# A change to a kernel

A Trainium2 kernel in Tile. Each change is traced through the code before it is run; then its result is given, and at the end why.

## The inputs

From the reference program:

~~~python
D_MODEL = 1024
BATCH = 1
SEQ = 512
DEPTH = 1
DEC_BATCH = 1
DEC_SEQ = 64
PAST_LEN = 128
CHUNK = 64
Q_BLOCK = 128
ROPE_THETA = 10000.0
NORM_EPS = 1e-6
NEG_INF = -1e30
MIX_WIDTH = D_MODEL
DIFF_HEADS = 4
DIFF_HEAD_DIM = 64
DIFF_WIDTH = DIFF_HEADS * 2 * DIFF_HEAD_DIM
MLA_HEADS = 4
MLA_Q_LORA = 256
MLA_KV_LORA = 128
MLA_NOPE = 128
MLA_ROPE = 64
MLA_V = 128
MLA_WIDTH = MLA_HEADS * MLA_V
MLA_SCALE = (MLA_NOPE + MLA_ROPE) ** -0.5
OFF_DQ = 0
OFF_DK = OFF_DQ + DIFF_WIDTH
OFF_DV = OFF_DK + DIFF_WIDTH
OFF_CQ = OFF_DV + DIFF_WIDTH
OFF_CKV = OFF_CQ + MLA_Q_LORA
OFF_KR = OFF_CKV + MLA_KV_LORA
IN_COLS = OFF_KR + MLA_ROPE
D_FF = 2816
CONV_W = 3
kernel_name = "hymba_diff_mla_convffn_stream_step"
_drawn_inputs = setup_inputs
def setup_inputs(seed: int = 0) -> dict:
    key = jax.random.key(seed)
    ks = jax.random.split(key, 32)
    f32 = jnp.float32
    def nrm(k, shape, scale=1.0):
        return jax.random.normal(k, shape, f32) * scale
    def gain(k, shape):
        return 1.0 + 0.05 * jax.random.normal(k, shape, f32)
    return {
        "x_prompt": nrm(ks[0], (BATCH, SEQ, D_MODEL)),
        "x_sample": nrm(ks[1], (DEC_BATCH, DEC_SEQ, D_MODEL)),
        "cache_diff_k": nrm(ks[2], (DEPTH, DEC_BATCH, PAST_LEN, DIFF_HEADS, 2, DIFF_HEAD_DIM)),
        "cache_diff_v": nrm(ks[3], (DEPTH, DEC_BATCH, PAST_LEN, DIFF_HEADS, 2 * DIFF_HEAD_DIM)),
        "cache_mla_ckv": nrm(ks[4], (DEPTH, DEC_BATCH, PAST_LEN, MLA_KV_LORA)),
        "cache_mla_krope": nrm(ks[5], (DEPTH, DEC_BATCH, PAST_LEN, MLA_ROPE)),
        "state_conv": nrm(ks[6], (DEPTH, DEC_BATCH, CONV_W - 1, D_FF)),
        "g_attn": gain(ks[7], (DEPTH, D_MODEL)),
        "w_in": nrm(ks[8], (DEPTH, D_MODEL, IN_COLS), D_MODEL ** -0.5),
        "lambda_q1": nrm(ks[9], (DEPTH, DIFF_HEAD_DIM), 0.1),
        "lambda_k1": nrm(ks[10], (DEPTH, DIFF_HEAD_DIM), 0.1),
        "lambda_q2": nrm(ks[11], (DEPTH, DIFF_HEAD_DIM), 0.1),
        "lambda_k2": nrm(ks[12], (DEPTH, DIFF_HEAD_DIM), 0.1),
        "g_diff_sub": gain(ks[13], (DEPTH, 2 * DIFF_HEAD_DIM)),
        "g_q_lora": gain(ks[14], (DEPTH, MLA_Q_LORA)),
        "w_q_b": nrm(ks[15], (DEPTH, MLA_Q_LORA, MLA_HEADS * (MLA_NOPE + MLA_ROPE)), MLA_Q_LORA ** -0.5),
        "g_kv_lora": gain(ks[16], (DEPTH, MLA_KV_LORA)),
        "w_kv_b": nrm(ks[17], (DEPTH, MLA_KV_LORA, MLA_HEADS * (MLA_NOPE + MLA_V)), MLA_KV_LORA ** -0.5),
        "w_out": nrm(ks[18], (DEPTH, MIX_WIDTH, D_MODEL), MIX_WIDTH ** -0.5),
        "g_ffn": gain(ks[19], (DEPTH, D_MODEL)),
        "w_up": nrm(ks[20], (DEPTH, D_MODEL, 2 * D_FF), D_MODEL ** -0.5),
        "w_conv": nrm(ks[21], (DEPTH, CONV_W, D_FF), CONV_W ** -0.5),
        "b_conv": nrm(ks[22], (DEPTH, D_FF), 0.01),
        "w_down": nrm(ks[23], (DEPTH, D_FF, D_MODEL), D_FF ** -0.5),
        "g_final": gain(ks[24], (D_MODEL,)),
    }
def setup_inputs(seed=0):
    import zlib
    import numpy as np
    out = dict(_drawn_inputs(seed))
    spreads = {}
    factors = {'lambda_q1': 18.539,
     'lambda_k1': 36.357,
     'g_q_lora': 8.0,
     'b_conv': 8.0,
     'lambda_q2': 8.0,
     'lambda_k2': 8.0}
    for name, (base, spread) in spreads.items():
        noise = np.random.default_rng([zlib.crc32(name.encode()), seed]).standard_normal(out[name].shape)
        drawn = base * np.exp(spread * noise) if base else spread * noise
        out[name] = __import__('jax').numpy.asarray(drawn.astype(out[name].dtype))
    for name, factor in factors.items():
        out[name] = (out[name] * factor).astype(out[name].dtype)
    return out
~~~

## The kernel

This version passes the check below.

~~~python
import math
from contextlib import ExitStack
import numpy as np
import concourse.bacc as bacc
import concourse.bass as bass
import concourse.tile as tile
from concourse import mybir
from concourse._compat import with_exitstack
from concourse.bass_utils import run_bass_kernel_spmd
F32 = mybir.dt.float32
F32R = mybir.dt.float32r
AF = mybir.ActivationFunctionType
ALU = mybir.AluOpType
AX = mybir.AxisListType
P = 128
D = 1024
KD = D // P
SEQ = 512
DEC = 64
PAST = 128
T = SEQ + DEC
TK = SEQ + PAST + DEC
HEADS = 4
DFF = 2816
NJ = DFF // P
CHUNK = 64
EPS = 1e-6
NEG = -1e30
LAM0 = 0.8 - 0.6 * math.exp(0.0)
MSCALE = 192.0 ** -0.5
DSCALE = 64.0 ** -0.5
GRP = ((0, 256), (256, 320))
SEGS = (4, 4, 4, 3, 3, 4)
V_GA, V_GF, V_GO = 0, 8, 16
V_GQ, V_GKV, V_GS = 24, 26, 27
V_CW, V_CB, V_ST = 28, 94, 116
V_LAM = 160
V_N = 160 + 256
@with_exitstack
def stream_step(ctx: ExitStack, tc: tile.TileContext, i, o):
    nc = tc.nc
    sb = ctx.enter_context(tc.tile_pool(name="sb", bufs=1))
    ps = ctx.enter_context(tc.tile_pool(name="ps", bufs=1, space=bass.MemoryType.PSUM))
    PS_BUFS = {"acc": 2, "S": 3, "T": 2, "O": 1}
    def psum(tag, name):
        return ps.tile([P, 512], F32, tag=tag, bufs=PS_BUFS[tag], name=name)
    def tmp(name, shape=(P, 580), tag="t", bufs=4, dt=F32):
        return sb.tile(list(shape), dt, tag=tag, bufs=bufs, name=name)
    def small(name, n, tag="sm"):
        return sb.tile([P, n], F32, tag=tag, bufs=16 if tag == "sm" else 8, name=name)
    def tt(out, a, b, op, eng=None):
        (eng or nc.vector).tensor_tensor(out=out, in0=a, in1=b, op=op)
    def stt(out, a, s, b, op0, op1):
        nc.vector.scalar_tensor_tensor(out=out, in0=a, scalar=s, in1=b, op0=op0, op1=op1)
    def split(hi, lo, src, eng=None):
        nc.scalar.copy(out=hi, in_=src)
        tt(lo, src, hi.bitcast(F32), ALU.subtract, eng)
    class Weights:
        def __init__(self, src, n, name):
            self.raw = sb.tile([P, 1024], F32, tag="wraw", bufs=3, name=name + "r")
            nc.sync.dma_start(out=self.raw[:, :n], in_=src)
            self.n = n
            self.name = name
            self.hi = self.lo = None
        def split(self, eng=None):
            n = self.n
            self.hi = sb.tile([P, 1024], F32R, tag="whi", bufs=4, name=self.name + "h")
            self.lo = sb.tile([P, 1024], F32R, tag="wlo", bufs=4, name=self.name + "l")
            split(self.hi[:, :n], self.lo[:, :n], self.raw[:, :n], eng)
            return self
    def mm3(out, w, wcols, x, xcols, k, first, last):
        wh, wl = w.hi[:, wcols], w.lo[:, wcols]
        xh, xl = x[0][k][:, xcols], x[1][k][:, xcols]
        nc.tensor.matmul(out, lhsT=wh, rhs=xh, start=first, stop=False)
        nc.tensor.matmul(out, lhsT=wh, rhs=xl, start=False, stop=False)
        nc.tensor.matmul(out, lhsT=wl, rhs=xh, start=False, stop=last)
    def gemm(out, w, woff, x, ks, xcols, m=P):
        for n, k in enumerate(ks):
            mm3(out, w, slice(woff + n * m, woff + (n + 1) * m), x, xcols, k,
                n == 0, n == len(ks) - 1)
    def quarters(name, dt=F32R):
        tiles = [sb.tile([P, 4, T], dt, tag="X", bufs=4, name=f"{name}{n}") for n in range(2)]
        return [tiles[k // 4][:, k % 4] for k in range(KD)], tiles
    vec = sb.tile([P, V_N], F32, tag="vec", name="vec")
    nc.sync.dma_start(out=vec, in_=i["vec"])
    ident = sb.tile([P, P], F32, tag="ident", name="ident")
    ones = sb.tile([P, P], F32, tag="ones", name="ones")
    mhalf = sb.tile([P, 1], F32, tag="mhalf", name="mhalf")
    nc.vector.memset(ones, 1.0)
    nc.vector.memset(mhalf, -0.5)
    def rsqrt_small(out, ms):
        tt(out, ms, mhalf[:ms.shape[0]].broadcast_to(list(ms.shape)), ALU.pow, nc.gpsimd)
    def norm_cols(sqs, cn, n, tag="acc", out=None):
        nt = (cn + P - 1) // P
        pc = psum(tag, "ncol")
        for t in range(nt):
            w = min(P, cn - t * P)
            for m, sq in enumerate(sqs):
                nc.tensor.matmul(pc[:w, t:t + 1], lhsT=sq[:, t * P:t * P + w], rhs=ones[:, 0:1],
                                 start=(m == 0), stop=(m == len(sqs) - 1))
        return norm_tail(pc, cn, n, out)
    def norm_tail(pc, cn, n, out=None):
        nt = (cn + P - 1) // P
        full = cn // P
        ms = small("ms", nt, "sn")
        if full < nt:
            nc.gpsimd.memset(ms[:, full:nt], 1.0)
            nc.vector.tensor_scalar(out=ms[:cn - full * P, full:nt], in0=pc[:cn - full * P, full:nt],
                                    scalar1=1.0 / n, scalar2=EPS, op0=ALU.mult, op1=ALU.add)
        nc.vector.tensor_scalar(out=ms[:, :full], in0=pc[:, :full], scalar1=1.0 / n, scalar2=EPS,
                                op0=ALU.mult, op1=ALU.add)
        rc = out if out is not None else small("rc", nt, "sn")
        rsqrt_small(rc[:, :nt], ms)
        return rc
    def spread(rc, c0, cn, tag="acc"):
        nt = (cn + P - 1) // P
        diag = tmp("diag", (P, 3, P), tag="ob", bufs=3)
        tt(diag[:, :nt, :], ident.unsqueeze(1).broadcast_to([P, nt, P]),
           rc[:, c0 // P:c0 // P + nt].unsqueeze(2).broadcast_to([P, nt, P]), ALU.mult)
        pb = psum(tag, "rbc")
        nc.tensor.matmul(pb[:, :cn], lhsT=ones, rhs=diag.rearrange("p a b -> p (a b)")[:, :cn],
                         start=True, stop=True)
        return pb
    warm = small("warm", 1)
    nc.scalar.activation(out=warm, in_=ones[:, 0:1], func=AF.Exp)
    (xh, xht), (xl, xlt) = quarters("xh"), quarters("xl")
    X = (xh, xl)
    xraw = sb.tile([P, KD, T], F32, tag="X3", name="xraw")
    w_k = []
    for k in range(KD):
        nc.sync.dma_start(out=xraw[:, k, :], in_=i["xT"][:, k, :])
        if k in (0, 3):
            w_k.append(Weights(i["w_in"][len(w_k)], 1024, f"wk{k}"))
    w_q = [Weights(i["w_in"][2], 1024, "wq0")]
    nc.sync.dma_start(out=ident, in_=i["ident"])
    sqt = sb.tile([P, KD, T], F32, tag="M", bufs=2, name="sqt")
    for k in range(KD):
        g = vec[:, V_GA + k:V_GA + k + 1]
        nc.scalar.activation(out=xh[k], in_=xraw[:, k, :], func=AF.Copy, scale=g)
        stt(xl[k], xraw[:, k, :], g, xh[k].bitcast(F32), ALU.mult, ALU.subtract)
        if k in (0, 3):
            w_k[k // 3].split()
        if k % 2 == 0:
            nc.scalar.activation(out=sqt[:, k, :], in_=xraw[:, k, :], func=AF.Square)
        else:
            tt(sqt[:, k, :], xraw[:, k, :], xraw[:, k, :], ALU.mult, nc.gpsimd)
            tt(sqt[:, k - 1, :], sqt[:, k - 1, :], sqt[:, k, :], ALU.add)
    cs = []
    for name in ("cos", "sin"):
        raw = tmp(name)
        nc.sync.dma_start(out=raw[:, :T], in_=i[name])
        cs.append(raw)
    w_q[0].split()
    w_q.append(Weights(i["w_in"][3], 1024, "wq1").split(nc.gpsimd))
    r_col = sb.tile([P, 5], F32, tag="rcol", name="r_col")
    norm_cols([sqt[:, k, :] for k in range(0, KD, 2)], T, D, "O", r_col)
    r_bc = sb.tile([P, T], F32, tag="r", name="r_bc")
    tabs = [tmp(name + "r", tag="rtab", bufs=2) for name in ("cos", "sin")]
    for c0, cn in GRP:
        pb = spread(r_col, c0, cn, "S")
        for n in range(2):
            tt(tabs[n][:, c0:c0 + cn], cs[n][:, c0:c0 + cn], pb[:, :cn], ALU.mult)
        nc.scalar.copy(out=r_bc[:, c0:c0 + cn], in_=pb[:, :cn])
    lv = vec[:, V_LAM:V_LAM + 256].rearrange("p (a b d) -> p a b d", a=2, b=2)
    lprod = tmp("lprod", (P, 2, 64), tag="rd", bufs=2)
    tt(lprod, lv[:, :, 0, :], lv[:, :, 1, :], ALU.mult)
    lsum = small("lsum", 2)
    nc.vector.tensor_reduce(out=lsum, in_=lprod, axis=AX.X, op=ALU.add)
    lexp = small("lexp", 2)
    nc.scalar.activation(out=lexp, in_=lsum, func=AF.Exp)
    nlam = sb.tile([P, 1], F32, tag="nlam", name="nlam")
    tt(nlam, lexp[:, 1:2], lexp[:, 0:1], ALU.subtract)
    nc.vector.tensor_scalar(out=nlam, in0=nlam, scalar1=-LAM0, scalar2=None, op0=ALU.add)
    gsub = sb.tile([P, 1], F32, tag="gsub", name="gsub")
    nc.vector.tensor_scalar(out=gsub, in0=vec[:, V_GS:V_GS + 1], scalar1=1.0 - LAM0, scalar2=None,
                            op0=ALU.mult)
    qkT = sb.tile([P, HEADS, T + TK], F32, tag="X3", name="qkT")
    qT = qkT[:, :, :T]
    kT = qkT[:, :, T:]
    vd = sb.tile([P, 6, 512], F32, tag="vd", name="vd")
    nc.sync.dma_start(out=kT[:, :, SEQ:SEQ + PAST], in_=i["c_dk"])
    nc.sync.dma_start(out=vd[:, 4, :], in_=i["c_dv"])
    def rope_evac(pa, c0, cn, ctab, stab, scale):
        out = []
        for tab in (ctab, stab):
            pr = tmp("pr", (P, 320), tag="rp", bufs=4)
            if scale is None:
                tt(pr[:, :cn], pa[:, :cn], tab[:, c0:c0 + cn], ALU.mult)
            else:
                stt(pr[:, :cn], pa[:, :cn], scale, tab[:, c0:c0 + cn], ALU.mult, ALU.mult)
            out.append(pr)
        return out
    def rope_pair(ws, x, ks, ctab, stab, stA, stB, scale, tags=("acc", "acc")):
        for g, (c0, cn) in enumerate(GRP):
            prods = []
            for n in range(2):
                acc = psum(tags[g], f"rp{n}")
                gemm(acc[:, :cn], ws[n], 0 if ws[0] is not ws[1] else n * len(ks) * P, x, ks,
                     slice(c0, c0 + cn))
                prods.append(rope_evac(acc, c0, cn, ctab, stab, scale))
            (ac, as_), (bc, bs) = prods
            tt(stA[:, c0:c0 + cn], ac[:, :cn], bs[:, :cn], ALU.subtract)
            tt(stB[:, c0:c0 + cn], bc[:, :cn], as_[:, :cn], ALU.add)
    def qk_pair(ws, pair, is_k, tags=("acc", "acc")):
        st = [tmp(f"st{n}") for n in range(2)]
        rope_pair(ws, X, range(KD), tabs[0], tabs[1], st[0], st[1], None if is_k else DSCALE, tags)
        for n in range(2):
            for hm in range(4):
                h, m = 2 * pair + hm // 2, hm % 2
                rows = slice(64 * m + 32 * n, 64 * m + 32 * n + 32)
                src = st[n][32 * hm:32 * hm + 32, :]
                if is_k:
                    nc.sync.dma_start(out=kT[rows, h, 0:SEQ], in_=src[:, 0:SEQ])
                    nc.sync.dma_start(out=kT[rows, h, SEQ + PAST:TK], in_=src[:, SEQ:T])
                else:
                    nc.sync.dma_start(out=qT[rows, h, :], in_=src[:, :T])
            if is_k:
                nc.sync.dma_start(out=o["kd"][2 * pair + n], in_=st[n][:, :T])
    def load_pair(idx):
        return [Weights(i["w_in"][idx + n], 1024, f"wi{idx + n}").split() for n in range(2)]
    qk_pair(w_k, 0, True, ("acc", "S"))
    qk_pair(w_q, 0, False, ("T", "acc"))
    lat = sb.tile([P, 2 * (2 * T + TK)], F32R, tag="M", bufs=2, name="lat")
    cq = lat[:, :4 * T].rearrange("p (s k t) -> p s k t", s=2, k=2)
    ckv = lat[:, 4 * T:].rearrange("p (s t) -> p s t", s=2)
    CQ = tuple([cq[:, n, k] for k in range(2)] for n in range(2))
    def latent(ws, n, gcol, outs, store):
        raws = []
        for w in ws:
            c = tmp("lc")
            for c0, cn in GRP:
                acc = psum("acc", "lacc")
                gemm(acc[:, :cn], w, 0, X, range(KD), slice(c0, c0 + cn))
                tt(c[:, c0:c0 + cn], acc[:, :cn], r_bc[:, c0:c0 + cn], ALU.mult)
            raws.append(c)
        for c0, cn in GRP:
            sqs = []
            for m, c in enumerate(raws):
                sq = tmp("lsq", (P, 320), tag="rp", bufs=4)
                nc.scalar.activation(out=sq[:, :cn], in_=c[:, c0:c0 + cn], func=AF.Square)
                sqs.append(sq)
            pb = spread(norm_cols(sqs, cn, n, "O"), 0, cn, "O")
            for m, c in enumerate(raws):
                stt(c[:, c0:c0 + cn], c[:, c0:c0 + cn], vec[:, gcol + m:gcol + m + 1], pb[:, :cn],
                    ALU.mult, ALU.mult)
        for m, c in enumerate(raws):
            for hi, lo, src in outs(m, c):
                split(hi, lo, src)
            if store is not None:
                nc.sync.dma_start(out=store, in_=c[:, :T])
    latent([Weights(i["w_in"][8 + n], 1024, f"wcq{n}").split() for n in range(2)], 256, V_GQ,
           lambda m, c: [(cq[:, 0, m, :], cq[:, 1, m, :], c[:, :T])], None)
    latent([Weights(i["w_in"][10], 1024, "wckv").split()], 128, V_GKV,
           lambda m, c: [(ckv[:, 0, 0:SEQ], ckv[:, 1, 0:SEQ], c[:, 0:SEQ]),
                         (ckv[:, 0, SEQ + PAST:TK], ckv[:, 1, SEQ + PAST:TK], c[:, SEQ:T])], o["ckv"])
    cc = tmp("cc", (P, P), tag="rd", bufs=2)
    nc.sync.dma_start(out=cc, in_=i["c_ckv"])
    split(ckv[:, 0, SEQ:SEQ + PAST], ckv[:, 1, SEQ:SEQ + PAST], cc)
    wv = [Weights(i["w_v"][n], 1024, f"wv{n}").split() for n in range(4)]
    xs = sb.tile([P, KD, P], F32R, tag="xs", name="xs")
    for n in range(2):
        nc.vector.tensor_copy(out=xs[:, 4 * n:4 * n + 4, 0:DEC], in_=xht[n][:, :, SEQ:T])
        nc.vector.tensor_copy(out=xs[:, 4 * n:4 * n + 4, DEC:P], in_=xlt[n][:, :, SEQ:T])
    for t in range(5):
        acc = psum("acc", "pv")
        for k in range(KD):
            wh = wv[k // 2].hi[:, (k % 2) * 512:(k % 2) * 512 + 512]
            wl = wv[k // 2].lo[:, (k % 2) * 512:(k % 2) * 512 + 512]
            a = xs[:, k, :] if t == 4 else xh[k][:, t * P:(t + 1) * P]
            nc.tensor.matmul(acc, lhsT=a, rhs=wh, start=(k == 0), stop=False)
            nc.tensor.matmul(acc, lhsT=a, rhs=wl, start=False, stop=(t == 4 and k == KD - 1))
            if t < 4:
                nc.tensor.matmul(acc, lhsT=xl[k][:, t * P:(t + 1) * P], rhs=wh, start=False,
                                 stop=(k == KD - 1))
        if t < 4:
            nc.scalar.activation(out=vd[:, t, :], in_=acc, func=AF.Copy, scale=r_col[:, t:t + 1])
        else:
            dst = vd[:DEC, 5, :]
            nc.scalar.copy(out=dst, in_=acc[DEC:P])
            tt(dst, dst, acc[:DEC], ALU.add)
            nc.scalar.activation(out=dst, in_=dst, func=AF.Copy, scale=r_col[:DEC, 4:5])
    nc.sync.dma_start(out=o["vp"], in_=vd[:, 0:4, :])
    nc.sync.dma_start(out=o["vs"], in_=vd[:DEC, 5, :])
    mixd = sb.tile([P, 2, HEADS, T], F32R, tag="M", bufs=2, name="mixd")
    def softmax(S, np_, nk, b, name):
        if b is not None:
            nc.vector.memset(S[0:64, nk - 64:nk], NEG)
        nmax = small("nmax", 1)
        nc.vector.tensor_reduce(out=nmax[:np_], in_=S[:np_, :nk], axis=AX.X, op=ALU.max, negate=True)
        p = sb.tile([P, 512], F32, tag="P", bufs=4, name=name)
        s = small("s", 1)
        nc.scalar.activation(out=p[:np_, :nk], in_=S[:np_, :nk], func=AF.Exp, bias=nmax[:np_],
                             accum_out=s[:np_])
        rs = small("rs", 1)
        nc.vector.reciprocal(out=rs[:np_], in_=s[:np_])
        return p, rs
    def transposed(a, nk, name):
        pt_ps = psum("T", "tp")
        pt = sb.tile([P, 512], F32, tag="PT", bufs=3, name=name)
        nb = (nk + P - 1) // P
        for n in range(nb):
            w = min(P, nk - n * P)
            nc.tensor.transpose(out=pt_ps[:w, n * P:n * P + P], in_=a[:, n * P:n * P + w],
                                identity=ident)
        full = nk // P * P
        nc.scalar.copy(out=pt[:, :full], in_=pt_ps[:, :full])
        if full < nk:
            nc.scalar.copy(out=pt[:nk - full, full:full + P], in_=pt_ps[:nk - full, full:full + P])
        return pt
    def diff_probs(score, nk, b):
        pr = []
        for m in range(2):
            S = psum("S", f"S{m}")
            score(S, m)
            pr.append(softmax(S, P, nk, b, f"p{m}"))
        (p0, r0), (p1, r1) = pr
        c1 = small("c1", 1)
        tt(c1, r1, nlam, ALU.mult)
        nc.vector.tensor_scalar(out=p0[:, :nk], in0=p0[:, :nk], scalar1=r0, scalar2=None, op0=ALU.mult)
        stt(p0[:, :nk], p1[:, :nk], c1, p0[:, :nk], ALU.mult, ALU.add)
        return transposed(p0, nk, "aT")
    def diff_block(h, b):
        nk = P * (b + 1)
        def score(S, m):
            nc.tensor.matmul(S[:, :nk], lhsT=qT[64 * m:64 * m + 64, h, b * P:(b + 1) * P],
                             rhs=kT[64 * m:64 * m + 64, h, 0:nk], start=True, stop=True)
        return diff_probs(score, nk, b)
    def diff_sample(pair):
        nk = PAST + DEC
        def score(S, m):
            for e in range(2):
                h = 2 * pair + e
                nc.tensor.matmul(S[64 * e:64 * e + 64, :nk], lhsT=qT[64 * m:64 * m + 64, h, SEQ:T],
                                 rhs=kT[64 * m:64 * m + 64, h, SEQ:TK], start=True, stop=True)
        return diff_probs(score, nk, None)
    def av_block(O, ocols, v, h, b, pt):
        for n in range(b + 1):
            nc.tensor.matmul(O[:, ocols], lhsT=v[:, n, h * P:(h + 1) * P], rhs=pt[:, n * P:(n + 1) * P],
                             start=(n == 0), stop=(n == b))
    def av_sample(O, ocols, v, h, pt):
        e = h % 2
        nc.tensor.matmul(O[:, ocols], lhsT=v[:, 4, h * P:(h + 1) * P], rhs=pt[:, 64 * e:64 * e + 64],
                         start=True, stop=False)
        nc.tensor.matmul(O[:, ocols], lhsT=v[:DEC, 5, h * P:(h + 1) * P],
                         rhs=pt[:DEC, P + 64 * e:P + 64 * e + 64], start=False, stop=True)
    def diff_norm(O, n, store):
        width = n * P
        ss = small("oss", n)
        for c in range(n):
            sq = tmp("osq", (P, P), tag="rd", bufs=2)
            nc.scalar.activation(out=sq, in_=O[:, c * P:(c + 1) * P], func=AF.Square,
                                 accum_out=ss[:, c:c + 1])
        ms = small("oms", n)
        nc.vector.tensor_scalar(out=ms, in0=ss, scalar1=1.0 / P, scalar2=EPS, op0=ALU.mult, op1=ALU.add)
        rn = small("orn", n)
        rsqrt_small(rn, ms)
        ob = sb.tile([P, 512], F32, tag="PT", bufs=3, name="ob")
        tt(ob[:, :width].rearrange("p (a b) -> p a b", b=P), O[:, :width].rearrange("p (a b) -> p a b", b=P),
           rn.unsqueeze(2).broadcast_to([P, n, P]), ALU.mult)
        ot = psum("T", "ot")
        for c in range(n):
            nc.tensor.transpose(out=ot[:, c * P:(c + 1) * P], in_=ob[:, c * P:(c + 1) * P], identity=ident)
        for hi, lo, cols in store:
            nc.scalar.activation(out=hi, in_=ot[:, cols], func=AF.Copy, scale=gsub)
            stt(lo, ot[:, cols], gsub, hi.bitcast(F32), ALU.mult, ALU.subtract)
    def av_tokens(O, orow, ocols, pts, n):
        for m, (lhsT, rhs) in enumerate(pts):
            nc.tensor.matmul(O[orow, ocols], lhsT=lhsT, rhs=rhs, start=(m == 0), stop=(m == n - 1))
    def diff_head(h):
        O = psum("O", "O")
        hc = slice(h * P, (h + 1) * P)
        for b in range(4):
            pt = diff_block(h, b)
            av_tokens(O, slice(0, P), slice(b * P, b * P + P),
                      [(pt[:, n * P:(n + 1) * P], vd[:, n, hc]) for n in range(b + 1)], b + 1)
        diff_norm(O, 4, [(mixd[:, 0, h, 0:SEQ], mixd[:, 1, h, 0:SEQ], slice(0, SEQ))])
    def diff_pair(pair):
        diff_head(2 * pair)
        diff_head(2 * pair + 1)
        pt = diff_sample(pair)
        O = psum("O", "Os")
        for e in range(2):
            h = 2 * pair + e
            hc = slice(h * P, (h + 1) * P)
            av_tokens(O, slice(64 * e, 64 * e + 64), slice(0, P),
                      [(pt[:, 64 * e:64 * e + 64], vd[:, 4, hc]),
                       (pt[:DEC, P + 64 * e:P + 64 * e + 64], vd[:DEC, 5, hc])], 2)
        diff_norm(O, 1, [(mixd[:, 0, 2 * pair + e, SEQ:T], mixd[:, 1, 2 * pair + e, SEQ:T],
                          slice(64 * e, 64 * e + 64)) for e in range(2)])
    diff_pair(0)
    qk_pair(load_pair(4), 1, True)
    qk_pair(load_pair(6), 1, False)
    wkr = Weights(i["w_kr"], 512, "wkr").split()
    krr = tmp("krr")
    for c0, cn in GRP:
        acc = psum("acc", "kracc")
        gemm(acc[:DEC, :cn], wkr, 0, X, range(KD), slice(c0, c0 + cn), m=DEC)
        nc.scalar.copy(out=krr[:DEC, c0:c0 + cn], in_=acc[:DEC, :cn])
    qn = sb.tile([P, HEADS, T], F32, tag="X", bufs=4, name="qn")
    qr = sb.tile([P, HEADS * T], F32R, tag="X", bufs=4, name="qr")
    qrp = qr[:, :HEADS * SEQ].rearrange("p (h t) -> p h t", h=HEADS)
    qrs = qr[:, HEADS * SEQ:]
    kr = sb.tile([P, 2, TK], F32R, tag="X", bufs=4, name="kr")
    knp = sb.tile([P, HEADS, SEQ], F32, tag="X", bufs=4, name="knp")
    kns = sb.tile([P, HEADS, PAST + DEC], F32, tag="kns", name="kns")
    krs = tmp("krs")
    nc.sync.dma_start(out=krs[0:32, :T], in_=krr[32:64, :T])
    nc.sync.dma_start(out=krs[32:64, :T], in_=krr[0:32, :T])
    ck, sk = tabs[0], tabs[1]
    kro = tmp("kro")
    tt(kro[:DEC, :T], krr[:DEC, :T], ck[:DEC, :T], ALU.mult)
    tt(krs[:DEC, :T], krs[:DEC, :T], sk[:DEC, :T], ALU.mult)
    tt(kro[0:32, :T], kro[0:32, :T], krs[0:32, :T], ALU.subtract)
    tt(kro[32:64, :T], kro[32:64, :T], krs[32:64, :T], ALU.add)
    nc.sync.dma_start(out=o["kr"], in_=kro[:DEC, :T])
    krd = tmp("krd", (P, TK), tag="krd", bufs=1)
    for e in range(2):
        rows = slice(64 * e, 64 * e + 64)
        nc.sync.dma_start(out=krd[rows, 0:SEQ], in_=kro[:DEC, 0:SEQ])
        nc.sync.dma_start(out=krd[rows, SEQ + PAST:TK], in_=kro[:DEC, SEQ:T])
        nc.sync.dma_start(out=krd[rows, SEQ:SEQ + PAST], in_=i["c_kr"])
    nc.scalar.copy(out=kr[:, 0, :], in_=krd)
    tt(kr[:DEC, 1, :], krd[:DEC], kr.bitcast(F32)[:DEC, 0, :], ALU.subtract)
    diff_pair(1)
    mtab = []
    for name in ("cos", "sin"):
        raw = tmp(name)
        nc.sync.dma_start(out=raw[:, :T], in_=i[name])
        mtab.append(raw)
    wr = Weights(i["w_qb"][:, 1024:], 512, "wqr").split()
    st = [tmp(f"qst{n}") for n in range(2)]
    rope_pair([wr, wr], CQ, range(2), mtab[0], mtab[1], st[0], st[1], MSCALE)
    for h in range(HEADS):
        qd = tmp("qd")
        for e in range(4):
            nc.sync.dma_start(out=qd[32 * e:32 * e + 32, :T], in_=st[e % 2][32 * h:32 * h + 32, :T])
        for dst, src in ((qrp[:, h, :], qd[:, :SEQ]), (qrs[:, h * DEC:(h + 1) * DEC], qd[:, SEQ:T])):
            nc.scalar.copy(out=dst, in_=src)
            tt(dst[DEC:P], src[DEC:P], dst.bitcast(F32)[DEC:P], ALU.subtract)
    wn = Weights(i["w_qb"][:, 0:1024], 1024, "wqn").split()
    for h in range(HEADS):
        for c0, cn in GRP:
            acc = psum("acc", "qnacc")
            gemm(acc[:, :cn], wn, h * 256, CQ, range(2), slice(c0, c0 + cn))
            nc.scalar.activation(out=qn[:, h, c0:c0 + cn], in_=acc[:, :cn], func=AF.Copy, scale=MSCALE)
    wkv = Weights(i["w_kvb"], 1024, "wkv").split()
    CK = ([ckv[:, 0]], [ckv[:, 1]])
    for h in range(HEADS):
        for c0, cn, dst in ((0, 256, knp), (256, 256, knp), (SEQ, PAST + DEC, kns)):
            acc = psum("acc", "knacc")
            gemm(acc[:, :cn], wkv, h * P, CK, range(1), slice(c0, c0 + cn))
            nc.scalar.copy(out=dst[:, h, c0 % SEQ:c0 % SEQ + cn], in_=acc[:, :cn])
    vm = sb.tile([P, 6, 512], F32, tag="vd", name="vm")
    for t in range(6):
        m = P if t < 5 else DEC
        a, b = ckv[:, 0, t * P:t * P + m], ckv[:, 1, t * P:t * P + m]
        acc = psum("acc", "vmacc")
        nc.tensor.matmul(acc[:m], lhsT=a, rhs=wkv.hi[:, 512:], start=True, stop=False)
        nc.tensor.matmul(acc[:m], lhsT=a, rhs=wkv.lo[:, 512:], start=False, stop=False)
        nc.tensor.matmul(acc[:m], lhsT=b, rhs=wkv.hi[:, 512:], start=False, stop=True)
        nc.scalar.copy(out=vm[:m, t, :], in_=acc[:m])
    mixm = sb.tile([P, 2, HEADS, T], F32R, tag="M", bufs=2, name="mixm")
    def mla_scores(S, h, b):
        nk = P * (b + 1)
        q = slice(b * P, b * P + P)
        nc.tensor.matmul(S[:, :nk], lhsT=qn[:, h, q], rhs=knp[:, h, :nk], start=True, stop=False)
        nc.tensor.matmul(S[:, :nk], lhsT=qrp[:, h, q], rhs=kr[:, 0, :nk], start=False, stop=False)
        nc.tensor.matmul(S[:, :nk], lhsT=qrp[:DEC, h, q], rhs=kr[:DEC, 1, :nk], start=False, stop=True)
    def mla_sample_scores(S, h):
        nk = PAST + DEC
        nc.tensor.matmul(S[:, :nk], lhsT=qrs[:, h * DEC:h * DEC + P], rhs=kr[:, 0, SEQ:TK], start=True, stop=False)
        nc.tensor.matmul(S[:, :nk], lhsT=qrs[:DEC, h * DEC:h * DEC + P], rhs=kr[:DEC, 1, SEQ:TK],
                         start=False, stop=False)
        for e in range(2):
            nc.tensor.matmul(S[64 * e:64 * e + 64, :nk], lhsT=qn[:, h + e, SEQ:T], rhs=kns[:, h + e, :],
                             start=False, stop=True)
    def mla_probs(S, nk, b):
        p, rs = softmax(S, P, nk, b, "pm")
        nc.vector.tensor_scalar(out=p[:, :nk], in0=p[:, :nk], scalar1=rs, scalar2=None, op0=ALU.mult)
        return transposed(p, nk, "pT")
    def mla_group(grp):
        c0, cn = GRP[grp]
        sampleT = None
        for h in range(HEADS):
            O = psum("O", "Om")
            for n, b in enumerate((2 * grp, 2 * grp + 1)):
                nk = P * (b + 1)
                S = psum("S", "Sm")
                mla_scores(S, h, b)
                av_block(O, slice(n * P, n * P + P), vm, h, b, mla_probs(S, nk, b))
            if grp == 1:
                if h % 2 == 0:
                    S = psum("S", "Sms")
                    mla_sample_scores(S, h)
                    sampleT = mla_probs(S, PAST + DEC, None)
                av_sample(O, slice(256, 320), vm, h, sampleT)
            ob = tmp("omb", (P, 320), tag="ob", bufs=3)
            nc.scalar.copy(out=ob[:, :cn], in_=O[:, :cn])
            split(mixm[:, 0, h, c0:c0 + cn], mixm[:, 1, h, c0:c0 + cn], ob[:, :cn])
    mla_group(0)
    mla_group(1)
    x1 = sb.tile([P, KD, T], F32, tag="X3", name="x1")
    nc.sync.dma_start(out=x1, in_=i["xT"])
    H2 = (quarters("h2h")[0], quarters("h2l")[0])
    def out_gemm(w, half, seg, x, ks, grp, f, tag="acc"):
        c0, cn = GRP[grp]
        acc = psum(tag, "yacc")
        gemm(acc[:, :cn], w, half, x, ks, slice(c0, c0 + cn))
        dst = x1[:, f, c0:c0 + cn]
        tt(dst, dst, acc[:, :cn], ALU.add)
    class Norm:
        def __init__(self, grp, name):
            self.c0, self.cn = GRP[grp]
            self.acc = tmp(name, (P, 320), tag="rtab", bufs=2)
            self.n = 0
        def add(self, f):
            src = x1[:, f, self.c0:self.c0 + self.cn]
            acc = self.acc[:, :self.cn]
            if self.n == 0:
                nc.scalar.activation(out=acc, in_=src, func=AF.Square)
            else:
                sq = tmp("nsq", (P, 320), tag="rd", bufs=2)
                nc.scalar.activation(out=sq[:, :self.cn], in_=src, func=AF.Square)
                tt(acc, acc, sq[:, :self.cn], ALU.add, nc.vector if f == 7 else nc.gpsimd)
            self.n += 1
        def finish(self):
            return spread(norm_cols([self.acc], self.cn, D, "O"), 0, self.cn, "O")
    MD = tuple([mixd[:, n, k] for k in range(HEADS)] for n in range(2))
    MM = tuple([mixm[:, n, k] for k in range(HEADS)] for n in range(2))
    for fp in range(4):
        w = Weights(i["w_out"][0, fp], 1024, f"wo{fp}").split()
        for e in range(2):
            for grp in range(2):
                out_gemm(w, e * 512, 0, MD, range(4), grp, 2 * fp + e)
    wo = [Weights(i["w_out"][1, fp], 1024, f"wp{fp}").split() for fp in range(4)]
    for grp in range(2):
        c0, cn = GRP[grp]
        nrm = Norm(grp, f"n2{grp}")
        for f in range(8):
            out_gemm(wo[f // 2], (f % 2) * 512, 1, MM, range(4), grp, f, ("T", "S")[grp])
            nrm.add(f)
        rn = nrm.finish()
        for k in range(KD):
            t = tmp("h2t", (P, 320), tag="rp", bufs=4)
            stt(t[:, :cn], x1[:, k, c0:c0 + cn], vec[:, V_GF + k:V_GF + k + 1], rn[:, :cn],
                ALU.mult, ALU.mult)
            split(H2[0][k][:, c0:c0 + cn], H2[1][k][:, c0:c0 + cn], t[:, :cn])
    cst = sb.tile([P, NJ, 4], F32, tag="cst", name="cst")
    zero = sb.tile([P, 2], F32, tag="zero", name="zero")
    nc.vector.memset(zero, 0.0)
    UP_TAGS = ("acc", "S")
    def up(j, act, slot):
        wg = Weights(i["w_up"][NJ + j], 1024, f"wg{j}").split()
        wu = Weights(i["w_up"][j], 1024, f"wu{j}").split()
        G = tmp("G", tag="rtab", bufs=2)
        nc.gpsimd.tensor_copy(out=G[:, 0:2], in_=zero)
        nc.gpsimd.tensor_copy(out=G[:, 514:516], in_=vec[:, V_ST + 2 * j:V_ST + 2 * j + 2])
        us = []
        for n, (c0, cn) in enumerate(GRP):
            acc = psum(("acc", "S")[n], "gacc")
            gemm(acc[:, :cn], wg, 0, H2, range(KD), slice(c0, c0 + cn))
            if n == 0:
                nc.scalar.copy(out=G[:, 2:258], in_=acc[:, :256])
            else:
                nc.scalar.copy(out=G[:, 258:514], in_=acc[:, :256])
                nc.scalar.copy(out=G[:, 516:580], in_=acc[:, 256:320])
        for n, (c0, cn) in enumerate(GRP):
            acc = psum(("acc", "S")[n], "uacc")
            gemm(acc[:, :cn], wu, 0, H2, range(KD), slice(c0, c0 + cn))
            us.append(acc)
        nc.gpsimd.tensor_copy(out=cst[:, j, 0:2], in_=G[:, 512:514])
        nc.gpsimd.tensor_copy(out=cst[:, j, 2:4], in_=G[:, 578:580])
        cw = [vec[:, V_CW + 3 * j + n:V_CW + 3 * j + n + 1] for n in range(3)]
        cb = vec[:, V_CB + j:V_CB + j + 1]
        c = tmp("conv", tag="t", bufs=4)
        nc.vector.tensor_scalar(out=c[:, :578], in0=G[:, 0:578], scalar1=cw[0], scalar2=cb,
                                op0=ALU.mult, op1=ALU.add)
        stt(c[:, :578], G[:, 1:579], cw[1], c[:, :578], ALU.mult, ALU.add)
        stt(c[:, :578], G[:, 2:580], cw[2], c[:, :578], ALU.mult, ALU.add)
        a = tmp("silu", tag="t", bufs=4)
        nc.scalar.activation(out=a[:, :578], in_=c[:, :578], func=AF.Silu)
        tt(c[:, 0:256], a[:, 0:256], us[0][:, :256], ALU.mult)
        tt(c[:, 256:512], a[:, 256:512], us[1][:, :256], ALU.mult)
        tt(c[:, 512:576], a[:, 514:578], us[1][:, 256:320], ALU.mult)
        split(act[:, 0, slot, :], act[:, 1, slot, :], c[:, :T])
    def down_w(s, base, fp):
        n = SEGS[s]
        return Weights(i[f"w_dn{s}"][fp], 2 * n * P, f"wd{s}{fp}").split()
    def down(s, act, last):
        n = SEGS[s]
        A = tuple([act[:, m, k] for k in range(n)] for m in range(2))
        if not last:
            for fp in range(4):
                w = down_w(s, 0, fp)
                for e in range(2):
                    for grp in range(2):
                        out_gemm(w, e * n * P, 2, A, range(n), grp, 2 * fp + e, tag="T")
            return
        ws = [down_w(s, 0, fp) for fp in range(4)]
        for grp in range(2):
            c0, cn = GRP[grp]
            nrm = Norm(grp, f"nf{grp}")
            for f in range(8):
                out_gemm(ws[f // 2], (f % 2) * n * P, 2, A, range(n), grp, f, tag=("acc", "S")[grp])
                nrm.add(f)
            rn = nrm.finish()
            for f in range(8):
                y = x1[:, f, c0:c0 + cn]
                stt(y, y, vec[:, V_GO + f:V_GO + f + 1], rn[:, :cn], ALU.mult, ALU.mult)
                nc.sync.dma_start(out=o["y"][f, :, c0:c0 + cn], in_=y)
    acts = []
    j = 0
    for s, n in enumerate(SEGS):
        act = sb.tile([P, 2, n, T], F32R, tag="M", bufs=2, name=f"act{s}")
        acts.append(act)
        for slot in range(n):
            up(j, act, slot)
            j += 1
        if s > 0:
            down(s - 1, acts[s - 1], False)
    nc.sync.dma_start(out=o["conv"], in_=cst)
    down(len(SEGS) - 1, acts[-1], True)
def _tables():
    inv = (np.float32(10000.0) ** (-np.arange(32, dtype=np.float32) * np.float32(2.0 / 64))).astype(np.float32)
    pos = np.concatenate([np.arange(SEQ), PAST + np.arange(DEC)]).astype(np.float32)
    ang = (pos[:, None] * inv[None, :]).astype(np.float32).astype(np.float64)
    cos = np.tile(np.cos(ang).T, (4, 1))
    sin = np.tile(np.sin(ang).T, (4, 1))
    f = lambda a: np.ascontiguousarray(a.astype(np.float32))
    return f(cos), f(sin)
def _ktiles(w):
    k, n = w.shape
    return np.ascontiguousarray(w.reshape(k // P, P, n).transpose(1, 0, 2)).reshape(P, -1)
def _layout(a):
    a = {k: np.asarray(v) for k, v in a.items()}
    d = {}
    x = np.concatenate([a["x_prompt"][0], a["x_sample"][0]], 0)
    d["xT"] = np.ascontiguousarray(x.T.reshape(KD, P, T).transpose(1, 0, 2))
    w_in = a["w_in"][0]
    tiles = []
    for pair in range(2):
        for off in (512, 0):
            for half in range(2):
                cols = np.concatenate([off + (4 * pair + hm) * 64 + 32 * half + np.arange(32)
                                       for hm in range(4)])
                tiles.append(w_in[:, cols])
    tiles += [w_in[:, 1536:1664], w_in[:, 1664:1792], w_in[:, 1792:1920]]
    d["w_in"] = np.stack([_ktiles(t) for t in tiles])
    d["w_kr"] = _ktiles(w_in[:, 1920:1984])
    wv = _ktiles(w_in[:, 1024:1536]).reshape(P, 4, 1024)
    d["w_v"] = np.ascontiguousarray(wv.transpose(1, 0, 2))
    wq = a["w_q_b"][0].reshape(256, 4, 192)
    nope = [_ktiles(wq[:, h, :128]) for h in range(4)]
    rope = [_ktiles(wq[:, :, 128 + 32 * n:160 + 32 * n].reshape(256, 128)) for n in range(2)]
    d["w_qb"] = np.ascontiguousarray(np.concatenate(nope + rope, 1))
    wk = a["w_kv_b"][0].reshape(128, 4, 256)
    d["w_kvb"] = np.ascontiguousarray(np.concatenate([wk[:, :, :128].reshape(128, 512),
                                                      wk[:, :, 128:].reshape(128, 512)], 1))
    wo = a["w_out"][0].reshape(2, 4, P, 4, 2, P)
    d["w_out"] = np.ascontiguousarray(wo.transpose(0, 3, 2, 4, 1, 5)).reshape(2, 4, P, 1024)
    wu = a["w_up"][0].reshape(KD, P, 2 * NJ, P)
    d["w_up"] = np.ascontiguousarray(wu.transpose(2, 1, 0, 3)).reshape(2 * NJ, P, 1024)
    wd = a["w_down"][0].reshape(NJ, P, 4, 2, P)
    j = 0
    for s, n in enumerate(SEGS):
        d[f"w_dn{s}"] = np.ascontiguousarray(wd[j:j + n].transpose(2, 1, 3, 0, 4)).reshape(4, P, 2 * n * P)
        j += n
    d["c_dk"] = np.ascontiguousarray(a["cache_diff_k"][0, 0].transpose(2, 3, 1, 0)).reshape(P, 4, PAST)
    d["c_dv"] = np.ascontiguousarray(a["cache_diff_v"][0, 0]).reshape(PAST, 512)
    d["c_ckv"] = np.ascontiguousarray(a["cache_mla_ckv"][0, 0].T)
    d["c_kr"] = np.ascontiguousarray(a["cache_mla_krope"][0, 0].T)
    fm = lambda v: v.reshape(-1, P).T
    lam = np.concatenate([a["lambda_q1"][0], a["lambda_k1"][0], a["lambda_q2"][0], a["lambda_k2"][0]])
    d["vec"] = np.ascontiguousarray(np.concatenate([
        fm(a["g_attn"][0]), fm(a["g_ffn"][0]), fm(a["g_final"]), fm(a["g_q_lora"][0]),
        fm(a["g_kv_lora"][0]), fm(a["g_diff_sub"][0]),
        a["w_conv"][0].reshape(3, NJ, P).transpose(2, 1, 0).reshape(P, -1),
        fm(a["b_conv"][0]),
        a["state_conv"][0, 0].reshape(2, NJ, P).transpose(2, 1, 0).reshape(P, -1),
        np.tile(lam[None], (P, 1))], 1))
    d["cos"], d["sin"] = _tables()
    d["ident"] = np.eye(P, dtype=np.float32)
    return d
_OUTS = {"kd": (4, P, T), "vp": (P, 4, 512), "vs": (DEC, 512), "ckv": (P, T), "kr": (DEC, T),
         "conv": (P, NJ, 4), "y": (KD, P, T)}
def kernel(**inputs):
    arrays = {"in_" + k: v for k, v in _layout(inputs).items()}
    nc = bacc.Bacc("TRN2", target_bir_lowering=False, num_devices=1)
    ins = {k[3:]: nc.dram_tensor(k, v.shape, mybir.dt.from_np(v.dtype), kind="ExternalInput").ap()
           for k, v in arrays.items()}
    outs = {k: nc.dram_tensor("out_" + k, s, F32, kind="ExternalOutput").ap() for k, s in _OUTS.items()}
    with tile.TileContext(nc) as tc:
        stream_step(tc, ins, outs)
    r = run_bass_kernel_spmd(nc, [arrays], core_ids=[0])
    g = {k: np.asarray(r.results[0]["out_" + k]) for k in _OUTS}
    y = g["y"].reshape(D, T).T
    kd = g["kd"].reshape(2, 2, 4, 32, T).transpose(4, 0, 2, 1, 3).reshape(T, 4, 2, 64)
    vp = g["vp"].transpose(1, 0, 2).reshape(SEQ, 4, 128)
    vs = g["vs"].reshape(DEC, 4, 128)
    ckv = g["ckv"].T
    kr = g["kr"].T
    conv = g["conv"].transpose(2, 1, 0).reshape(4, DFF)
    c = np.ascontiguousarray
    return (c(y[None, :SEQ]), c(y[None, SEQ:]),
            c(kd[None, None, :SEQ]), c(vp[None, None]), c(ckv[None, None, :SEQ]), c(kr[None, None, :SEQ]),
            c(conv[None, None, :2]),
            c(kd[None, None, SEQ:]), c(vs[None, None]), c(ckv[None, None, SEQ:]), c(kr[None, None, SEQ:]),
            c(conv[None, None, 2:]))
~~~

## The check

Each version is built for the chip and then run in the instruction-level simulator with its race detector on. The run must end, and the outputs must be finite and agree with the reference within bounds. A version can fail by a data race, a semaphore race, a deadlock, NaN or inf, wrong values, a read of memory that it has not written, or a refusal by the build. The simulator fills memory that was never written with NaN and refuses most reads of bytes that still belong to an earlier tile. Tile gives a tile its slot at its first write; tiles of one tag take their slots in the order in which the code first writes them, while other ready work may be reordered; a deadlock over slots is found when the kernel is built.

## Change 1, to the kernel above

~~~diff
--- before.py
+++ after.py
@@ -41,7 +41,7 @@
     nc = tc.nc
     sb = ctx.enter_context(tc.tile_pool(name="sb", bufs=1))
     ps = ctx.enter_context(tc.tile_pool(name="ps", bufs=1, space=bass.MemoryType.PSUM))
-    PS_BUFS = {"acc": 2, "S": 3, "T": 2, "O": 1}
+    PS_BUFS = {"acc": 2, "S": 4, "T": 1, "O": 1}
     def psum(tag, name):
         return ps.tile([P, 512], F32, tag=tag, bufs=PS_BUFS[tag], name=name)
     def tmp(name, shape=(P, 580), tag="t", bufs=4, dt=F32):
@@ -282,18 +282,20 @@
     nc.sync.dma_start(out=o["vp"], in_=vd[:, 0:4, :])
     nc.sync.dma_start(out=o["vs"], in_=vd[:DEC, 5, :])
     mixd = sb.tile([P, 2, HEADS, T], F32R, tag="M", bufs=2, name="mixd")
-    def softmax(S, np_, nk, b, name):
-        if b is not None:
-            nc.vector.memset(S[0:64, nk - 64:nk], NEG)
-        nmax = small("nmax", 1)
-        nc.vector.tensor_reduce(out=nmax[:np_], in_=S[:np_, :nk], axis=AX.X, op=ALU.max, negate=True)
-        p = sb.tile([P, 512], F32, tag="P", bufs=4, name=name)
-        s = small("s", 1)
-        nc.scalar.activation(out=p[:np_, :nk], in_=S[:np_, :nk], func=AF.Exp, bias=nmax[:np_],
-                             accum_out=s[:np_])
-        rs = small("rs", 1)
-        nc.vector.reciprocal(out=rs[:np_], in_=s[:np_])
-        return p, rs
+    def softmax(S, nk, masked, sums, name):
+        m = sums.shape[1]
+        Sv = S[:, :m * nk].rearrange("p (m k) -> p m k", m=m)
+        if masked:
+            nc.vector.memset(Sv[0:64, :, nk - 64:nk], NEG)
+        nmax = small("nmax", 2)
+        nc.vector.tensor_reduce(out=nmax[:, :m], in_=Sv, axis=AX.X, op=ALU.max, negate=True)
+        ps_ = []
+        for n in range(m):
+            p = sb.tile([P, 512], F32, tag="P", bufs=4, name=name)
+            nc.scalar.activation(out=p[:, :nk], in_=Sv[:, n], func=AF.Exp, bias=nmax[:, n:n + 1],
+                                 accum_out=sums[:, n:n + 1])
+            ps_.append(p)
+        return ps_
     def transposed(a, nk, name):
         pt_ps = psum("T", "tp")
         pt = sb.tile([P, 512], F32, tag="PT", bufs=3, name=name)
@@ -307,32 +309,32 @@
         if full < nk:
             nc.scalar.copy(out=pt[:nk - full, full:full + P], in_=pt_ps[:nk - full, full:full + P])
         return pt
-    def diff_probs(score, nk, b):
+    def diff_probs(score, nk, masked, sums):
         pr = []
         for m in range(2):
-            S = psum("S", f"S{m}")
-            score(S, m)
-            pr.append(softmax(S, P, nk, b, f"p{m}"))
-        (p0, r0), (p1, r1) = pr
-        c1 = small("c1", 1)
-        tt(c1, r1, nlam, ALU.mult)
-        nc.vector.tensor_scalar(out=p0[:, :nk], in0=p0[:, :nk], scalar1=r0, scalar2=None, op0=ALU.mult)
-        stt(p0[:, :nk], p1[:, :nk], c1, p0[:, :nk], ALU.mult, ALU.add)
+            S = psum("S", "S")
+            score(S[:, :nk], m)
+            pr += softmax(S, nk, masked, sums[:, m:m + 1], "p")
+        p0, p1 = pr
+        c1 = small("c1", 2)
+        nc.vector.reciprocal(out=c1[:, 0:1], in_=sums[:, 1:2])
+        stt(c1[:, 1:2], sums[:, 0:1], nlam, c1[:, 0:1], ALU.mult, ALU.mult)
+        stt(p0[:, :nk], p1[:, :nk], c1[:, 1:2], p0[:, :nk], ALU.mult, ALU.add)
         return transposed(p0, nk, "aT")
-    def diff_block(h, b):
+    def diff_block(h, b, sums):
         nk = P * (b + 1)
         def score(S, m):
-            nc.tensor.matmul(S[:, :nk], lhsT=qT[64 * m:64 * m + 64, h, b * P:(b + 1) * P],
+            nc.tensor.matmul(S, lhsT=qT[64 * m:64 * m + 64, h, b * P:(b + 1) * P],
                              rhs=kT[64 * m:64 * m + 64, h, 0:nk], start=True, stop=True)
-        return diff_probs(score, nk, b)
-    def diff_sample(pair):
+        return diff_probs(score, nk, True, sums)
+    def diff_sample(pair, sums):
         nk = PAST + DEC
         def score(S, m):
             for e in range(2):
                 h = 2 * pair + e
-                nc.tensor.matmul(S[64 * e:64 * e + 64, :nk], lhsT=qT[64 * m:64 * m + 64, h, SEQ:T],
+                nc.tensor.matmul(S[64 * e:64 * e + 64], lhsT=qT[64 * m:64 * m + 64, h, SEQ:T],
                                  rhs=kT[64 * m:64 * m + 64, h, SEQ:TK], start=True, stop=True)
-        return diff_probs(score, nk, None)
+        return diff_probs(score, nk, False, sums)
     def av_block(O, ocols, v, h, b, pt):
         for n in range(b + 1):
             nc.tensor.matmul(O[:, ocols], lhsT=v[:, n, h * P:(h + 1) * P], rhs=pt[:, n * P:(n + 1) * P],
@@ -343,7 +345,7 @@
                          start=True, stop=False)
         nc.tensor.matmul(O[:, ocols], lhsT=v[:DEC, 5, h * P:(h + 1) * P],
                          rhs=pt[:DEC, P + 64 * e:P + 64 * e + 64], start=False, stop=True)
-    def diff_norm(O, n, store):
+    def diff_norm(O, n, sums, store):
         width = n * P
         ss = small("oss", n)
         for c in range(n):
@@ -351,7 +353,9 @@
             nc.scalar.activation(out=sq, in_=O[:, c * P:(c + 1) * P], func=AF.Square,
                                  accum_out=ss[:, c:c + 1])
         ms = small("oms", n)
-        nc.vector.tensor_scalar(out=ms, in0=ss, scalar1=1.0 / P, scalar2=EPS, op0=ALU.mult, op1=ALU.add)
+        s0 = sums[:, :, 0]
+        stt(ms, s0, EPS, s0, ALU.mult, ALU.mult)
+        stt(ms, ss, 1.0 / P, ms, ALU.mult, ALU.add)
         rn = small("orn", n)
         rsqrt_small(rn, ms)
         ob = sb.tile([P, 512], F32, tag="PT", bufs=3, name="ob")
@@ -369,15 +373,17 @@
     def diff_head(h):
         O = psum("O", "O")
         hc = slice(h * P, (h + 1) * P)
+        sums = sb.tile([P, 4, 2], F32, tag="sums", bufs=3, name="sums")
         for b in range(4):
-            pt = diff_block(h, b)
+            pt = diff_block(h, b, sums[:, b])
             av_tokens(O, slice(0, P), slice(b * P, b * P + P),
                       [(pt[:, n * P:(n + 1) * P], vd[:, n, hc]) for n in range(b + 1)], b + 1)
-        diff_norm(O, 4, [(mixd[:, 0, h, 0:SEQ], mixd[:, 1, h, 0:SEQ], slice(0, SEQ))])
+        diff_norm(O, 4, sums, [(mixd[:, 0, h, 0:SEQ], mixd[:, 1, h, 0:SEQ], slice(0, SEQ))])
     def diff_pair(pair):
         diff_head(2 * pair)
         diff_head(2 * pair + 1)
-        pt = diff_sample(pair)
+        sums = sb.tile([P, 1, 2], F32, tag="sums", bufs=3, name="ssums")
+        pt = diff_sample(pair, sums[:, 0])
         O = psum("O", "Os")
         for e in range(2):
             h = 2 * pair + e
@@ -385,7 +391,7 @@
             av_tokens(O, slice(64 * e, 64 * e + 64), slice(0, P),
                       [(pt[:, 64 * e:64 * e + 64], vd[:, 4, hc]),
                        (pt[:DEC, P + 64 * e:P + 64 * e + 64], vd[:DEC, 5, hc])], 2)
-        diff_norm(O, 1, [(mixd[:, 0, 2 * pair + e, SEQ:T], mixd[:, 1, 2 * pair + e, SEQ:T],
+        diff_norm(O, 1, sums, [(mixd[:, 0, 2 * pair + e, SEQ:T], mixd[:, 1, 2 * pair + e, SEQ:T],
                           slice(64 * e, 64 * e + 64)) for e in range(2)])
     diff_pair(0)
     qk_pair(load_pair(4), 1, True)
@@ -459,6 +465,7 @@
         nc.tensor.matmul(acc[:m], lhsT=a, rhs=wkv.lo[:, 512:], start=False, stop=False)
         nc.tensor.matmul(acc[:m], lhsT=b, rhs=wkv.hi[:, 512:], start=False, stop=True)
         nc.scalar.copy(out=vm[:m, t, :], in_=acc[:m])
+    SCALE_ENG = nc.vector
     mixm = sb.tile([P, 2, HEADS, T], F32R, tag="M", bufs=2, name="mixm")
     def mla_scores(S, h, b):
         nk = P * (b + 1)
@@ -475,8 +482,12 @@
             nc.tensor.matmul(S[64 * e:64 * e + 64, :nk], lhsT=qn[:, h + e, SEQ:T], rhs=kns[:, h + e, :],
                              start=False, stop=True)
     def mla_probs(S, nk, b):
-        p, rs = softmax(S, P, nk, b, "pm")
-        nc.vector.tensor_scalar(out=p[:, :nk], in0=p[:, :nk], scalar1=rs, scalar2=None, op0=ALU.mult)
+        sums = small("msum", 1)
+        p, = softmax(S, nk, b is not None, sums, "p")
+        rs = small("mrs", 1)
+        nc.vector.reciprocal(out=rs, in_=sums)
+        SCALE_ENG.tensor_scalar(out=p[:, :nk], in0=p[:, :nk], scalar1=rs, scalar2=1.0, op0=ALU.mult,
+                                op1=ALU.mult)
         return transposed(p, nk, "pT")
     def mla_group(grp):
         c0, cn = GRP[grp]
@@ -537,7 +548,7 @@
         c0, cn = GRP[grp]
         nrm = Norm(grp, f"n2{grp}")
         for f in range(8):
-            out_gemm(wo[f // 2], (f % 2) * 512, 1, MM, range(4), grp, f, ("T", "S")[grp])
+            out_gemm(wo[f // 2], (f % 2) * 512, 1, MM, range(4), grp, f, ("acc", "S")[grp])
             nrm.add(f)
         rn = nrm.finish()
         for k in range(KD):
@@ -594,7 +605,7 @@
                 w = down_w(s, 0, fp)
                 for e in range(2):
                     for grp in range(2):
-                        out_gemm(w, e * n * P, 2, A, range(n), grp, 2 * fp + e, tag="T")
+                        out_gemm(w, e * n * P, 2, A, range(n), grp, 2 * fp + e, tag=("T", "O")[grp])
             return
         ws = [down_w(s, 0, fp) for fp in range(4)]
         for grp in range(2):
~~~

### Trace

1. Hunks in order.
- `PS_BUFS`: "S" 3→4, "T" 2→1; PSUM banks.
- `softmax`: takes `sums`, views `S` as `Sv` [P, m, nk], `nmax` is two columns wide, the reciprocal is removed; tags "sm", "P".
- `diff_probs`, `diff_block`, `diff_sample`: pass `S[:, :nk]` and slices of `sums`; `c1` has two columns; the scaling of `p0` by `r0` is removed.
- `diff_norm`: `ms` is built from `ss` and `sums[:, :, 0]` by two `stt`.
- `diff_head`, `diff_pair`: new tag "sums", bufs=3, shapes [P,4,2] and [P,1,2].
- `mla_probs`: own `msum`, `mrs`; `tensor_scalar` with `scalar2=1.0` on `nc.vector`.
- First `out_gemm` pass with `Norm`: tag "T"→"acc" for group 0.
- `down`: tag "T"→("T","O")[grp].

2. Bank count. 2+4+1+1 = 8 tiles of [128,512] fp32, 2 KiB per partition each. The Trainium skill, "PSUM — Partial Sum Buffer", gives 8 banks of 2 KiB, so the total is 16 KiB and fits exactly.

3. Can one "T" slot deadlock? The users of "T" before the FFN follow.
- `qk_pair(w_q, 0, False, ("T", "acc"))`, g=0: `rp0` is filled by `gemm`, then `rope_evac` reads it twice into `pr` tiles. `rp1` needs the slot only after those two reads. The reads need "rp" slots (4) held by the previous pair's group 1, released by its `tt` into `stA`/`stB`, which need no "T". Closed.
- `transposed`: `pt_ps` is written by the transposes and read by `nc.scalar.copy(out=pt...)`. `pt` needs a "PT" slot (3). Earlier `pt` tiles are released by `av_tokens`, which need the "O" slot. `O` of head h waits for the previous `O`, whose last read is `tt(ob..., O...)`.
- Cycle question: at a head boundary, can later `tp` or `pt` tiles take slots that `ob` and `ot` need? Tiles of one tag are first written in code order. The "PT" order is aT(b0..b3), `ob`, then aT of the next head. The "T" order is tp×4, `ot`, then the next tp. `ob` needs one of three slots, freed by `av_tokens` of the same head. `ot` needs tp(b3) released, which its copy does. The next head's tp follows `ot`, whose reads (`activation`, `stt` into `mixd`) depend on nothing later.
- `mixd` takes an "M" slot; `sqt` is released early and `lat` holds the other. Every wait points backwards in code order.

4. "O" in `down`. Each `yacc` is written by `gemm` and released by `tt(dst, dst, acc[:, :cn], ALU.add)` before the next tile of its tag is written. The previous "O" tile is `rn` from `nrm.finish()`, last read by the `h2t` `stt` ops, before the FFN. In the last `down`, `Norm.finish` takes "O" twice: `pc` is read by `norm_tail` before `spread` writes `pb`, and earlier `yacc` tiles precede both in code. `up` holds `us[0]` ("acc") and `us[1]` ("S"), neither of which the non-last `down` uses. The "acc" swap in the `wo` pass also frees each tile by its `tt`. No tile of these tags outlives a later writer that it depends on.

5. Shapes in `softmax`. In `diff_probs`, `sums[:, m:m + 1]` is [P,1], so the inner m = 1 and `Sv` is [P,1,nk] with nk = 128, 256, 384, 512, or 192 for the sample. `tensor_reduce` over X gives [P,1] into `nmax[:, :1]`. Column 1 of `nmax` is never written, and `bias=nmax[:, n:n + 1]` with n=0 never reads it. The mask `Sv[0:64, :, nk - 64:nk]` covers the same columns as before (64:128 for b=0, 448:512 for b=3). In `mla_probs`, `b is not None` is True for b=0, and False for the sample. `S[64 * e:64 * e + 64]` on `S[:, :192]` is [64,192], the former slice.

6. Who writes `sums`? `accum_out=sums[:, n:n + 1]` writes column (b, m) for b = 0..3 and m = 0, 1: all 8 words. Within block b both exps precede the reciprocal of `sums[:, 1:2]` and the read of `sums[:, 0:1]`. `diff_norm` reads `sums[:, :, 0]` after all four blocks; it is [P,4] with step 2, a legal SBUF operand for DVE. For `ssums` it is [P,1], matching `ms` with n=1. `c1[:, 0:1]` is written by the reciprocal before the `stt` reads it. The "sums" slots run h0, h1, sample, then h2 reuses slot 0 after `diff_norm` of h0. Rows line up: `O[:, b*P:...]` has query tokens on partitions, as does block b's `S`. For the sample, partitions 64e..64e+63 are head 2·pair+e in both. All reads have a writer.

7. Algebra. The old value is a = p0/s0 + nlam·p1/s1. The new value is p0 + p1·(s0·nlam/s1) = s0·a. So O' = s0·O, ss' = s0²·ss, and ms' = ss'/128 + EPS·s0² = s0²·(ss/128 + EPS). Since s0 ≥ 1, rn' = rn/s0 and `ob` = O'·rn' = O·rn, the same value up to rounding.

8. Range. Does the factor s0 overflow? The inputs are enlarged: q1 has std 1.8539 and k1 3.6357, so the product has std 6.74 and the sum over 64 has std about 54. The second sum has std 0.64·8 ≈ 5. So λ = exp(sum1) − exp(sum2) + 0.2 can be huge.
- fp32 ends at ln ≈ 88.72. The passing version computes `ss` = Σ₁₂₈ O² with O ≈ λ·o. Per-row `ss` overflows when 2·lnλ + ln(Σo²) > 88.72.
- The largest Σo² comes from concentrated rows. Scores have std near 1, so a 64-key row has Σw² ≈ e/64 ≈ 0.04, outliers about 0.15, and Σo² ≈ 5 to 20. The old limit is lnλ ≈ 42.9.
- New version: ss' = λ²·s0²·128·Σw². With nk = 512, the maximum score is about 3, s0 ≈ 512·e^0.5/e³ ≈ 42, and up to about 120 on rows with a low maximum or small q. Σw² ≈ 0.003 to 0.005, so Σo² ≈ 0.5. Then s0²·Σo² ≈ 900 typically and about 7000 at worst, ln ≈ 8.9. The new limit is lnλ ≈ 39.9.
- A window lnλ ≈ 40 to 43 (λ ≈ 2e17 to 4e18) lets the old code pass and overflows `ss` here through `AF.Square` with `accum_out`. Then `ms` is inf and `rn` is 0.

9. Where does λ lie? The drawn values are not printed. Four of the six factors are a round 8.0, while the two that set sum1 are 18.539 and 36.357. These raise sum1's spread from 0.64 to 54. Factors so specific point to a chosen sum1 near the top of the usable range, bounded above by lnλ ≈ 43 since the old version passes. A negative sum1 would leave λ governed by exp(sum2) and no overflow. The printed lines cannot settle the sign.

10. Remaining. `tensor_scalar` with pointer `rs` and immediate 1.0 multiplies by rs, on DVE with SBUF operands. The "sm" tag now holds fewer live tiles per block, three (two `nmax`, `c1`) against 16 slots. SBUF grows by 3×32 bytes per partition for "sums".

11. Weighing. Slots, banks and first writes close at steps 2 to 6. The riskiest new access is `s0 = sums[:, :, 0]`, covered by `accum_out=sums[:, n:n + 1]`. The one open fault is numeric: dropping the division by s0 lifts `ss` by up to s0² ≈ 10⁴ under a λ enlarged on purpose. It would occur on every schedule if λ falls in the window. The forecast is an inf in `ss`/`ms` of `diff_norm`, with a pass as the close alternative.

Verdict before the run: it produces NaN or inf (chance of passing: 45 in 100).

### Result

The version passed the check.

## Why change 1 passed

A near version failed with a data race:

~~~text
PsumBankConflict: PSUM bank conflict (core 0): PE WRITE(S_892) and the earlier PE WRITE(S_892) both use PSUM bank 3, partitions 0-31, and nothing orders them: the earlier instruction is PE instruction #490 and engine PE is only synchronized with PE instructions through #449. PSUM collision: two Tensor Engine matmuls from different row tiles (stationary operands at SBUF partitions 0 and 64, tiling mode 64x128) write the same PSUM bank quadrant (partitions 0-127 and 0-127) without ordering. The PE array runs different row tiles of one tiling mode concurrently; on trn2 this is NRT error 1004 (PSUM_COLLISION) at 4 or more fp32 columns per matmul and silently wrong sums at 1-2 columns.
[cut]
~~~

From that version to this one:

~~~diff
--- before.py
+++ after.py
@@ -42,5 +42,5 @@
     sb = ctx.enter_context(tc.tile_pool(name="sb", bufs=1))
     ps = ctx.enter_context(tc.tile_pool(name="ps", bufs=1, space=bass.MemoryType.PSUM))
-    PS_BUFS = {"acc": 2, "S": 3, "T": 2, "O": 1}
+    PS_BUFS = {"acc": 2, "S": 4, "T": 1, "O": 1}
     def psum(tag, name):
         return ps.tile([P, 512], F32, tag=tag, bufs=PS_BUFS[tag], name=name)
@@ -311,16 +311,10 @@
         return pt
     def diff_probs(score, nk, masked, sums):
-        if nk <= 256:
+        pr = []
+        for m in range(2):
             S = psum("S", "S")
-            for m in range(2):
-                score(S[:, m * nk:(m + 1) * nk], m)
-            p0, p1 = softmax(S, nk, masked, sums, "p")
-        else:
-            pr = []
-            for m in range(2):
-                S = psum("S", "S")
-                score(S[:, :nk], m)
-                pr += softmax(S, nk, masked, sums[:, m:m + 1], "p")
-            p0, p1 = pr
+            score(S[:, :nk], m)
+            pr += softmax(S, nk, masked, sums[:, m:m + 1], "p")
+        p0, p1 = pr
         c1 = small("c1", 2)
         nc.vector.reciprocal(out=c1[:, 0:1], in_=sums[:, 1:2])
@@ -555,5 +549,5 @@
         nrm = Norm(grp, f"n2{grp}")
         for f in range(8):
-            out_gemm(wo[f // 2], (f % 2) * 512, 1, MM, range(4), grp, f, ("T", "S")[grp])
+            out_gemm(wo[f // 2], (f % 2) * 512, 1, MM, range(4), grp, f, ("acc", "S")[grp])
             nrm.add(f)
         rn = nrm.finish()
@@ -612,5 +606,5 @@
                 for e in range(2):
                     for grp in range(2):
-                        out_gemm(w, e * n * P, 2, A, range(n), grp, 2 * fp + e, tag="T")
+                        out_gemm(w, e * n * P, 2, A, range(n), grp, 2 * fp + e, tag=("T", "O")[grp])
             return
         ws = [down_w(s, 0, fp) for fp in range(4)]
~~~

The easiest place to break is the pair of score matmuls in `diff_probs`. They take `lhsT=qT[64 * m:64 * m + 64, ...]`, so m=0 and m=1 start at SBUF partitions 0 and 64 and run on different row tiles. The rule is in the message and in the Trainium skill, "PSUM — Partial Sum Buffer": different row tiles of one tiling mode must not write one bank quadrant without ordering.

The line that keeps it is `S = psum("S", "S")` inside `for m in range(2)`. Each map gets its own [128,512] fp32 tile, one whole bank, and a slot that comes round again is written only after the earlier tile's readers finish. In `diff_sample` the two matmuls into one `S` share m and write partitions 0-63 and 64-127.

The near version allocated one `S` for `nk <= 256` and wrote `S[:, m * nk:(m + 1) * nk]` for both m. The columns were disjoint and the bank was the same. The message matches: two PE writes of `S_892`, bank 3, stationary operands at partitions 0 and 64, likely the first block `diff_block` scores (nk = 128).

Dropping the division by s0 is exact up to rounding, because `stt(ms, s0, EPS, s0, ...)` scales EPS by s0². The pass shows the outputs finite and within bounds for these inputs; `ss` and λ are not printed; a larger λ and the chip are not run.

The trace in hindsight. Steps 9 and 11 went wrong. Step 9 said "Factors so specific point to a chosen sum1 near the top of the usable range". That reads intent into two constants; no printed line gives sum1. Step 9's "from 0.64 to 54" is also wrong: without factors the spread of the sum is 0.1 × 0.1 × 8 = 0.08, and with factors of 8.0 it is about 5.1; 0.64 is the spread of one product in the second sum.

Step 8's own numbers bound the risk. Sum1 has std 8 × 6.74 ≈ 54, and the failing window for lnλ is 39.9 to 42.9, about 3 wide. A draw lands there about 2% of the time, given that the old version passes. Step 11 nevertheless ranked it above a pass, after steps 2 to 7 had closed banks, slots, first writes and algebra.

No step visited the row tiles of the score matmuls. Step 5 checked only the shape of `S[:, :nk]`, not that `qT[64 * m:64 * m + 64]` needs one bank per m, which `S = psum("S", "S")` inside the loop gives. Step 10's "fewer live tiles per block, three" omits nothing in `diff_probs` and holds.

To carry over. When a change touches how score matmuls with stationary operands at partitions 0 and 64 get their PSUM tile, check that each row tile writes its own bank quadrant or that the writes are ordered. When a normalisation is deferred, weigh an overflow by the width of its window against the input's spread, not by how the input factors look.
